# A change to a kernel

A Trainium2 kernel in raw Bass. Each change is traced through the code before it is run; then its result is given, and at the end why.

## The inputs

From the reference program:

~~~python
D_MODEL = 1024
BATCH = 1
SEQ = 512
DEPTH = 2
DEC_BATCH = 8
DEC_SEQ = 4
PAST_LEN = 4096
PAGE_SIZE = 128
MIX_WIDTH = D_MODEL
HEAD_DIM = 64
A_HEADS = 4
A_WIDTH = A_HEADS * HEAD_DIM
A_CHUNK = 128
B_GROUPS = 4
B_WIDTH = MIX_WIDTH // 4
CONV_W = 3
C_HEADS = 8
C_WIDTH = C_HEADS * HEAD_DIM
RET_CHUNK = 128
ROPE_BASE = 10000.0
D_FF = -(-8 * D_MODEL // (3 * 256)) * 256
IN_COLS = 2 * A_WIDTH + 3 * B_WIDTH + 4 * C_WIDTH
EPS = 1e-6
kernel_name = 'hybrid_gmlp_shortconv_retention_step'
_drawn_inputs = setup_inputs
def setup_inputs(seed: int = 0) -> dict:
    key = jax.random.key(seed)
    ks = jax.random.split(key, 24)
    nrm = jax.random.normal
    f32 = jnp.float32
    return {
        'x_prompt': nrm(ks[0], (BATCH, SEQ, D_MODEL), f32),
        'x_sample': nrm(ks[1], (DEC_BATCH, DEC_SEQ, D_MODEL), f32),
        'state_ret': nrm(ks[2], (DEPTH, DEC_BATCH, C_HEADS, HEAD_DIM, HEAD_DIM), f32),
        'state_conv': nrm(ks[3], (DEPTH, DEC_BATCH, CONV_W - 1, B_WIDTH), f32),
        'w_in': nrm(ks[4], (DEPTH, D_MODEL, IN_COLS), f32) * D_MODEL ** -0.5,
        'w_out': nrm(ks[5], (DEPTH, MIX_WIDTH, D_MODEL), f32) * MIX_WIDTH ** -0.5,
        'w_s': nrm(ks[6], (DEPTH, A_HEADS, A_CHUNK, A_CHUNK), f32) * A_CHUNK ** -0.5,
        'b_s': 1.0 + 0.1 * nrm(ks[7], (DEPTH, A_HEADS, A_CHUNK), f32),
        'ln_g': 1.0 + 0.05 * nrm(ks[8], (DEPTH, A_WIDTH), f32),
        'ln_b': 0.02 * nrm(ks[9], (DEPTH, A_WIDTH), f32),
        'conv_w': nrm(ks[10], (DEPTH, CONV_W, B_WIDTH), f32) * CONV_W ** -0.5,
        'g_pre_mix': 1.0 + 0.05 * nrm(ks[11], (DEPTH, D_MODEL), f32),
        'g_post_mix': 1.0 + 0.05 * nrm(ks[12], (DEPTH, D_MODEL), f32),
        'g_pre_ffn': 1.0 + 0.05 * nrm(ks[13], (DEPTH, D_MODEL), f32),
        'g_post_ffn': 1.0 + 0.05 * nrm(ks[14], (DEPTH, D_MODEL), f32),
        'w_gate': nrm(ks[15], (DEPTH, D_MODEL, D_FF), f32) * D_MODEL ** -0.5,
        'w_up': nrm(ks[16], (DEPTH, D_MODEL, D_FF), f32) * D_MODEL ** -0.5,
        'w_down': nrm(ks[17], (DEPTH, D_FF, D_MODEL), f32) * D_FF ** -0.5,
    }
def setup_inputs(seed=0):
    import zlib
    import numpy as np
    out = dict(_drawn_inputs(seed))
    spreads = {}
    factors = {'ln_b': 2.877}
    for name, (base, spread) in spreads.items():
        noise = np.random.default_rng([zlib.crc32(name.encode()), seed]).standard_normal(out[name].shape)
        drawn = base * np.exp(spread * noise) if base else spread * noise
        out[name] = __import__('jax').numpy.asarray(drawn.astype(out[name].dtype))
    for name, factor in factors.items():
        out[name] = (out[name] * factor).astype(out[name].dtype)
    return out
~~~

## The kernel

This version passes the check below. Parts that the changes do not touch are left out, as marked.

~~~python
from contextlib import ExitStack
import numpy as np
import concourse.bass as bass
from concourse import mybir
F32 = mybir.dt.float32
F32R = mybir.dt.float32r
ACT = mybir.ActivationFunctionType
ALU = mybir.AluOpType
P = 128
DEPTH, D, FF = 2, 1024, 2816
SEQ, DB, DS = 512, 8, 4
NS = DB * DS
T = SEQ + NS
H2 = T // 2
CH = 128
NC = SEQ // CH
HEADS, HD, AHEADS = 8, 64, 4
HP = HEADS // 2
# ... lines 19 to 23 left out
K01, K23, V01, V23, Q01, Q23, AV, AU, BB, BC, BX, G01, G23 = range(13)
WIN_COLUMNS = [7, 8, 9, 10, 5, 6, 1, 0, 2, 3, 4, 11, 12]
N_WIN = 2 * len(WIN_COLUMNS)
N_WOUT = 8
N_FFN = 4 * (FF // 256)
DOWN_K = [4, 4, 4, 4, 4, 2]
N_DOWN = 4 * len(DOWN_K)
OUT0, FFN0, DOWN0 = N_WIN, N_WIN + N_WOUT, N_WIN + N_WOUT + N_FFN
UNITS = DOWN0 + N_DOWN
# ... lines 33 to 38 stand in the diff
N_CONST = 576
T_DM, T_DMS, T_COS, T_SIN, T_QD, T_TRIL, T_TRILS = 0, 1024, 1280, 1824, 2368, 3008, 3136
N_TAB = 3168
def tables():
# ... lines 43 to 49 left out
    for hp in range(HP):
# ... lines 51 to 58 left out
    for hp in range(2):
# ... lines 60 to 67 left out
    same = (js[None] // DS == js[:, None] // DS) & (ds_ >= 0)
# ... lines 69 to 75 stand in the diff
    t[:, T_COS:T_COS + T] = np.cos(ang)
    t[:, T_SIN:T_SIN + T] = np.sin(ang) * sign
    qi = np.concatenate([j, js % DS]) + 1.0
    for hp in range(HP):
# ... lines 80 to 85 left out
class Signal:
    def __init__(self, sem, per_layer):
# ... lines 88 to 94 stand in the diff
        self.n += 1
        return self.n
def build(nc, x_prompt, x_sample, state_ret, state_conv, w_in, w_out, w_s, b_s, ln_g, ln_b, conv_w,
# ... lines 98 to 100 left out
    with ctx:
        at = [(nc.sbuf_base + 31) // 32 * 32]
        def sb(name, shape, dt=F32, where=None):
            size = 4 * int(np.prod(shape[1:]))
            if where is None:
                where = at[0]
                at[0] += (size + 31) // 32 * 32
            buf = nc.alloc_sbuf_tensor_at(name, shape, dt, offset=where)
            place[name] = where
            return buf
        place = {}
        cst = sb("cst", [P, N_CONST])
# ... lines 113 to 116 left out
        eps = sb("eps", [P, 1])
# ... lines 118 to 120 left out
        acc = sb("acc", [P, 2, T])
        E = [sb(f"evac{i}", [P, 2, T]) for i in range(2)]
# ... lines 123 to 132 left out
        at[0] = mix0
# ... lines 134 to 136 left out
        qo = sb("qo", [P, HP, T])
# ... lines 138 to 143 stand in the diff
        vexp = sb("vexp", [NS, 4, DB, HD], F32, place["probs"])
        sg = sb("sg", [P, HP, T])
# ... lines 146 to 148 left out
        a_u = sb("a_u", [P, 2, T])
# ... lines 150 to 160 left out
        ws_t = sb("ws_t", [P, AHEADS, CH])
# ... lines 162 to 170 left out
        at[0] = mix0
        xrow = sb("xrow", [P, NC + 1, D])
        ident = cst[:, C_ID:C_ID + P]
        ps = ctx.enter_context(nc.psum_tensor("ps", [P, 8, 512], F32))
        def sem(name):
            return ctx.enter_context(nc.semaphore(name))
        def signal(name, per=0):
            return Signal(sem(name), per)
# ... lines 179 to 189 left out
        tables_landed = signal("tables_landed", 16 * 13)
# ... lines 191 to 200 left out
        post_sq = signal("post_sq", 2 * 8)
# ... lines 202 to 207 left out
        win_done, win_out = signal("win_done", N_WIN // 2), signal("win_out", N_WIN)
        wide_done = signal("wide_done", 8)
        gate_done, gate_out = signal("gate_done", 11), signal("gate_out", 22)
# ... lines 211 to 223 stand in the diff
        z_made, z_last_made, z_rows_made = signal("z_made", 1), signal("z_last_made", 1), signal("z_rows_made", 1)
        b_made = signal("b_made", 1)
        ab_hi_made, ab_lo_made = signal("ab_hi_made", 2), signal("ab_lo_made", 2)
        values_spread, sample_state = signal("values_spread", 2), signal("sample_state", 4)
        silu_g = signal("silu_g", 2)
        c_made, c_hi_made, c_lo_made = signal("c_made", 2), signal("c_hi_made", 2), signal("c_lo_made", 2)
        y_stored = signal("y_stored")
        vec_own = Own(sem("vec_own"), VEC_OWN)
# ... lines 232 to 236 left out
        def alone(eng):
            eng.sem_inc(waits_carried, 1)
        def pair_done(eng, layer, half, done, n, pos, more=0):
# ... lines 240 to 243 left out
        def over(ap, shape):
            return ap.to_broadcast(shape)
        @block.sync
        def _(sp):
            def load(layer, pos, more, src, nk=4):
                s = pos % RING
                sp.wait_ge(w_used[s], USES[s] * layer + pos // RING + more + 1)
                alone(sp)
                sp.dma_start(w_raw[s][:, 0:nk, :], src).then_inc(w_landed[s], 16)
            def part(w, layer, k0, nk, c0):
                rows = w[bass.ds(layer, 1), P * k0:P * (k0 + nk), bass.ds(c0, 256)]
                return rows.rearrange("o (k p) c -> p (o k) c", p=P)
            with sp.Fori(0, DEPTH) as l:
# ... lines 257 to 265 stand in the diff
                            load(l, FFN0 + 2 * i + kh, j, part(w, l, 4 * kh, 4, j * 256))
# ... lines 267 to 270 left out
        def _(pool):
            pool.memset(ones[:], 1.0).then_inc(eps_set, 1)
            pool.memset(eps[:], EPS).then_inc(eps_set, 1)
            pool.dma_start(cst[:], const).then_inc(const_landed, 16)
# ... lines 275 to 319 left out
        def _(pe):
# ... lines 321 to 377 left out
            with pe.Fori(0, DEPTH) as l:
                task = [0]
                def task_done(ins):
                    ins.then_inc(mix_pe.sem, 1)
                    task[0] += 1
                def after(signal, n):
                    pe.wait_ge(signal.sem, signal.at(l, n))
                def setup_weights():
                    pe.wait_ge(tables_landed.sem, tables_landed.at(l, 16 * 13))
# ... lines 387 to 391 left out
                def setup_rows():
                    after(spatial_made, 1)
                    pe.wait_ge(r_pre_made.sem, r_pre_made.at(l, 2))
                    for hp in range(2):
                        pe.matmul(ps[:, 7, CH * hp:CH * hp + CH], cst[0:AHEADS, C_SEL + P * hp:C_SEL + P * hp + P],
# ... lines 397 to 408 stand in the diff
                        transpose(ps[:, bank, P * c:P * c + P], src[:, P * c:P * c + P], ident)
                    task_done(transpose(ps[0:NS, rows_bank, dst_c:dst_c + P], src[:, SEQ:T], ident))
                def turn_k(hp):
                    def free():
                        pe.wait_ge(roped.sem, roped.at(l, hp // 2 + 1))
                        after(*((k_tok_made, hp - 1) if hp >= 2 else (setup_read, 1)))
                    turn(kT[:, hp, :], 4 + hp % 2, P * hp, 6, free)
                def turn_v(hp):
                    def free():
                        pe.wait_ge(win_out.sem, win_out.at(l, 2 * (V01 + hp // 2) + 2))
                        if hp >= 2:
                            after(v_tok_made, hp - 1)
                        else:
                            after(k_tok_made, hp + 3)
                    turn(E[(V01 + hp // 2) % 2][:, hp % 2, :], 4 + hp % 2, P * hp, 7, free)
# ... lines 424 to 444 left out
                def attend(c):
# ... lines 446 to 449 left out
                    else:
# ... lines 451 to 456 stand in the diff
                        pe.matmul(out, v_tok[:, c, HD * h:HD * h + HD], probs[:, c % 2, by_parity(h), :],
# ... lines 458 to 460 left out
                    for h in range(HEADS):
                        rows = slice(HD * (h % 2), HD * (h % 2) + HD)
                        mm = pe.matmul(ps[rows, 7, HD * (h // 2):HD * (h // 2) + HD],
# ... lines 464 to 469 stand in the diff
                        mm = pe.matmul(ps[0:NS, 4 + h % 2, NS * (h // 2):NS * (h // 2) + NS], kT[rows, h // 2, SEQ:T],
                                       qo[rows, h // 2, SEQ:T], start=True, stop=True)
                    return mm
                def attend_s():
# ... lines 474 to 489 left out
                def state_s(r, banks):
                    after(values_spread, r + 1)
                    for i, hp in enumerate((2 * r, 2 * r + 1)):
                        for e in range(2):
                            h = 2 * hp + e
                            mm = pe.matmul(ps[HD * e:HD * e + HD, banks[i], 0:512],
                                           k_tok[0:NS, NC, HD * h:HD * h + HD],
                                           vexp[:, 2 * i + e].rearrange("p b e -> p (b e)"),
                                           start=True, stop=True)
                    task_done(mm)
# ... lines 500 to 518 left out
                def chunk_step(c):
                    def run():
                        attend(c)
                        if c == 0:
                            after(vn_read, 2)
                        elif c == 1:
                            after(mixed_read, 1)
                        elif c == 2:
                            after(mixed_read, 2)
                        if c < NC - 1:
                            task_done(scores(c + 1))
                        else:
                            after(probs_made, 4)
# ... lines 532 to 547 stand in the diff
                        if kh == 0 and pair:
                            pe.wait_ge(win_out.sem, win_out.at(l, 2 * (pair - 1) + half + 1))
                    unit(l, u, 0, range(4 * kh, 4 * kh + 4), from_h, 0, kh == 0, kh == 1,
                         win_done if kh else None, before,
# ... lines 552 to 587 stand in the diff
                        for kh in range(2):
                            def before(half, kh=kh, out=out):
                                if kh == 0:
                                    pe.wait_ge(out.sem, out.at(l, j * 2 + half + 1))
                            part = h_ready(l, 1, kh) if first and i == 0 else (lambda half: None)
                            unit(l, FFN0 + 2 * i + kh, j, range(4 * kh, 4 * kh + 4), from_h, i,
                                 kh == 0, kh == 1, done if kh else None, before, part)
                            if first and i == 0 and kh == 1:
# ... lines 596 to 602 stand in the diff
                    for g in range(2):
                        k0 = 0
                        for i, nk in enumerate(DOWN_K):
# ... lines 606 to 615 stand in the diff
                sum_squares(l, post_acc, 8, post_sum, (0, 1), (7, 8))
# ... lines 617 to 627 left out
        def _(act):
# ... lines 629 to 631 left out
            def split(layer, pos, more=0, nk=4):
                s = pos % RING
                act.wait_ge(w_landed[s], (USES[s] * layer + pos // RING + more + 1) * 16)
                act.activation(w_hi[s][:, 0:nk, :], w_raw[s][:, 0:nk, :], ACT.Copy).then_inc(w_hi_made[s], 1)
# ... lines 636 to 639 left out
            with act.Fori(0, DEPTH) as l:
                def after(signal, n):
                    act.wait_ge(signal.sem, signal.at(l, n))
# ... lines 643 to 662 left out
                def post_pair(norm, pair, gain, group, pos):
                    for half in range(2):
                        n = 8 * norm + 2 * pair + half
                        pair_done(act, l, half, wide_done, 4 * norm + pair + 1, pos)
                        for ct in range(2):
                            k = 2 * pair + ct
                            act.activation(y[:, k, cols(half)], ps[:, 4 * group + 2 * half + ct, 0:H2], ACT.Copy,
                                           scale=prm[:, gain + k:gain + k + 1]).then_inc(y_made.sem, 1)
                        if pair:
                            act.wait_ge(post_acc.sem, post_acc.at(l, n - 1))
                        act.activation(E[0][:, :, cols(half)], bank_pair(group, half), ACT.Square)\
                           .then_inc(post_sq.sem, 1)
                def post_roots(norm):
                    for half in range(2):
                        act.wait_ge(post_sum.sem, post_sum.at(l, 2 * norm + half + 1))
                        act.activation(r_post[:, 0, cols(half)], ps[:, half, 0:H2], ACT.Sqrt,
                                       bias=eps[:, 0:1], scale=1.0 / D).then_inc(post_root.sem, 1)
# ... lines 680 to 685 left out
                def swap(pair, n):
                    act.wait_ge(win_out.sem, win_out.at(l, 2 * pair + 2))
                    if n:
                        act.wait_ge(roped.sem, roped.at(l, n))
                    for qd_ in range(4):
                        to = 32 * (qd_ ^ 1)
# ... lines 692 to 710 stand in the diff
                       .then_inc(ln_rooted.sem, 1)
                for u in range(N_WIN):
                    split(l, u + LEAD)
                    pair, kh = u // 2, u % 2
# ... lines 715 to 722 left out
                    if u == 14:
# ... lines 724 to 735 stand in the diff
                        after(z_made, 1)
                        act.activation(z_last[:, :, 0:2], z_p[:, :, SEQ:SEQ + 2], ACT.Copy)
                        for ct in range(2):
# ... lines 739 to 777 stand in the diff
                pre_norm(1, G_PRE_FFN, updated)
                def ffn_pair(j, first):
# ... lines 780 to 783 left out
                    for half in range(2):
                        act.wait_ge(gate_out.sem, gate_out.at(l, j * 2 + half + 1 + 2))
# ... lines 786 to 816 left out
        def _(vec):
            vec.sem_inc(gate_out.sem, 2)
            vec.sem_inc(up_out.sem, 2)
            def split(layer, pos, more=0, nk=4):
                s = pos % RING
                vec.wait_ge(w_hi_made[s], USES[s] * layer + pos // RING + more + 1)
                vec.tensor_tensor(w_lo[s][:, 0:nk, :], w_raw[s][:, 0:nk, :], w_hi[s][:, 0:nk, :], ALU.subtract)\
                   .then_inc(w_lo_made[s], 1)
# ... lines 825 to 829 left out
            with vec.Fori(0, DEPTH) as l:
                vec_own.n = 0
                def after(signal, n):
                    vec.wait_ge(signal.sem, signal.at(l, n))
                def then(ins):
                    after(vec_own, vec_own.mark(ins))
# ... lines 836 to 864 left out
                def post_add(norm, pair, half):
                    n = 8 * norm + 2 * pair + half
                    vec.wait_ge(post_sq.sem, post_sq.at(l, n + 1) + 4)
                    if pair == 0:
                        vec.tensor_copy(acc[:, :, cols(half)], E[0][:, :, cols(half)]).then_inc(post_acc.sem, 1)
                    else:
                        vec.wait_ge(post_acc.sem, post_acc.at(l, n - 1))
                        vec.tensor_tensor(acc[:, :, cols(half)], acc[:, :, cols(half)], E[0][:, :, cols(half)],
                                          ALU.add).then_inc(post_acc.sem, 1)
# ... lines 874 to 896 left out
                def rope(pair, n, dst):
# ... lines 898 to 901 left out
                    vec.tensor_tensor(out, E[pair % 2][:], cos, ALU.mult)
                    vec.wait_ge(swapped.sem, swapped.at(l, n + 1))
# ... lines 904 to 910 stand in the diff
                            k_tok[:, 0:NC, P * hp + HD * e:P * hp + HD * e + HD],
                            ps[:, 4 + hp % 2, :].rearrange("p (c f) -> p c f", c=NC)[:, :, HD * e:HD * e + HD],
                            kdec[:, e:e + 1], None, ALU.mult)
                    ins.then_inc(k_tok_made.sem, 1)
                    if hp == HP - 1:
                        vec.tensor_tensor(
                            k_tok[0:NS, NC, :].rearrange("p (h d) -> p h d", h=HEADS),
# ... lines 918 to 925 stand in the diff
                def q_decay(c):
                    qdec = tab[:, T_QD:T_QD + 640].rearrange("p (q i) -> p q i", q=HP)
                    vec.tensor_tensor(qd[:], qo[:, :, P * c:P * c + P], qdec[:, :, 0:CH], ALU.mult).then_inc(q_decayed.sem, 1)
                def state_out(c):
                    upd = ps[:, 7, 0:HP * HD].rearrange("p (q e) -> p q e", q=HP)
                    if c == 0:
                        vec.tensor_copy(st_p[:], upd).then_inc(state_made.sem, 1)
                        return
# ... lines 934 to 939 stand in the diff
                    n_own = vec_own.mark(ins)
                    after(vec_own, n_own)
                    alone(vec)
                    for c in chunks:
                        ins = vec.bn_aggr(mv[0:m, c, :], bn[0:m, c, :])
                    ins.then_inc(ln_stats.sem, 1)
# ... lines 946 to 951 left out
                    ins.then_inc(vn_read.sem, 1)
# ... lines 953 to 957 left out
                for u in range(N_WIN):
                    split(l, u + LEAD)
                    pair, kh = u // 2, u % 2
                    if u == 1:
                        recip_pre(0)
                    if kh:
# ... lines 964 to 989 stand in the diff
                                            ps[:, 7, 256 + 2 * DB * ct:256 + 2 * DB * (ct + 1)]
                                            .rearrange("p (b w) -> p b w", w=2))
                        vec.tensor_tensor(ws_s[:], ps[0:NS, 6, 0:NS * AHEADS].rearrange("p (h i) -> p h i", h=AHEADS),
                                               over(tab[0:NS, T_TRILS:T_TRILS + NS].rearrange("p (o i) -> p o i", o=1),
                                                    [NS, AHEADS, NS]), ALU.mult).then_inc(setup_read.sem, 1)
# ... lines 995 to 997 left out
                    if kh and pair in (Q01, Q23):
                        rope(pair, pair - Q01 + 2, qo)
# ... lines 1000 to 1019 stand in the diff
                                                    mixed[:, hp], over(bs[:, hp:hp + 1, :], [P, NC, CH]), ALU.add)
                        ins.then_inc(mixed_read.sem, 1)
# ... lines 1022 to 1035 stand in the diff
                        for ct in range(2):
                            ins = vec.tensor_tensor(z_s[:, ct, :, 2:],
                                                    zi[0][:, ct, SEQ:T].rearrange("p (b t) -> p b t", t=DS),
                                                    zi[1][:, ct, SEQ:T].rearrange("p (b t) -> p b t", t=DS), ALU.mult)
                        ins.then_inc(z_made.sem, 1)
                        after(z_made, 1)
                        out = E[BC % 2]
                        for tap in range(3):
                            for ct in range(2):
# ... lines 1045 to 1048 left out
                                for o, z in pairs:
                                    if tap == 0:
                                        ins = vec.tensor_scalar(o, z, w, None, ALU.mult)
                                    else:
                                        ins = vec.scalar_tensor_tensor(o, z, w, o, ALU.mult, ALU.add)
                            then(ins)
                        vec.tensor_tensor(b_b[:], b_b[:], out[:], ALU.mult).then_inc(b_made.sem, 1)
                        after(ab_hi_made, 1)
                        vec.tensor_tensor(a_lo[:], a_u[:], ab_hi[:, 0:2, :], ALU.subtract).then_inc(ab_lo_made.sem, 1)
# ... lines 1058 to 1064 stand in the diff
                    def expand(r):
# ... lines 1066 to 1070 left out
                        ins.then_inc(values_spread.sem, 1)
                    def state_s_out(r, banks):
                        for i, hp in enumerate((2 * r, 2 * r + 1)):
                            ins = vec.scalar_tensor_tensor(
                                st_s[:, hp].rearrange("p b e -> p (b e)"), st_s[:, hp].rearrange("p b e -> p (b e)"),
# ... lines 1076 to 1108 stand in the diff
                    split(l, FFN0 + 2, j)
                    split(l, FFN0 + 3, j)
# ... lines 1111 to 1116 left out
                    for half in range(2):
                        scaled_out(acc, 1, half, up_out, up_done, j + 1, FFN0 + 3, j)
                        vec.wait_ge(silu_made.sem, silu_made.at(l, j * 2 + half + 1))
                        vec.wait_ge(up_out.sem, up_out.at(l, j * 2 + half + 1 + 2))
                        vec.tensor_tensor(acc[:, :, cols(half)], acc[:, :, cols(half)], E[1][:, :, cols(half)],
                                          ALU.mult).then_inc(f_made.sem, 1)
# ... lines 1123 to 1161 left out
~~~

## The check

Each version is built for the chip and then run in the instruction-level simulator with its race detector on. The run must end, and the outputs must be finite and agree with the reference within bounds. A version can fail by a data race, a semaphore race, a deadlock, NaN or inf, wrong values, a read of memory that it has not written, or a refusal by the build. The simulator fills memory that was never written with NaN and refuses most reads of bytes that still belong to an earlier tile.

## Change 1, to the kernel above

~~~diff
--- before.py
+++ after.py
@@ -33,6 +33,16 @@
 RING = 4
 USES = [sum(1 for u in range(UNITS) if u % RING == s) for s in range(RING)]
 LEAD = 2
+TASKS_AFTER = {
+    1: ["setup_weights"], 2: ["setup_rows"], 3: ["turn_k0"], 4: ["turn_k1"], 5: ["turn_k2"], 6: ["turn_k3"],
+    7: ["turn_v0"], 8: ["turn_v1"], 9: ["turn_v2"], 10: ["turn_v3"], 13: ["scores0"], 14: ["turn_av"],
+    15: ["turn_av_s"], 16: ["chunk0"], 17: ["mix_tokens", "norm_o0"], 18: ["chunk1"],
+    19: ["mix_tokens_s", "norm_o1"], 20: ["chunk2"], 21: ["norm_o2"], 22: ["chunk3"],
+    23: ["attend_s", "norm_o3"], 24: ["norm_o4", "state_s0"], 25: ["state_s1"],
+}
+TASK = {name: n + 1 for n, name in enumerate(t for ts in TASKS_AFTER.values() for t in ts)}
+OUT_ORDER = [(0, 0), (1, 0), (0, 1), (1, 1), (2, 0), (2, 1), (3, 0), (3, 1)]
+OUT_LAST = {2: 0, 3: 1, 5: 2, 7: 3}
 G_PRE_MIX, G_POST_MIX, G_PRE_FFN, G_POST_FFN, CONV = 0, 8, 16, 24, 32
 NPRM = 38
 C_ID, C_BLK, C_CDEC, C_CDECS, C_KDEC, C_KDECS, C_BMASK, C_REP, C_SEL = 0, 128, 256, 260, 264, 272, 280, 288, 320
@@ -69,7 +79,7 @@
     dms = np.where(same[None], np.exp(log_g[:, None, None] * np.maximum(ds_, 0)[None]), 0) * scale
     t[:NS, T_DMS:T_DMS + 256] = dms[order].transpose(1, 0, 2).reshape(NS, -1)
     half = HD // 2
-    inv = f(10000.0) ** (-np.arange(half, dtype=f) / f(half))
+    inv = (10000.0 ** (-np.arange(half) / half)).astype(f)
     pos = np.concatenate([np.arange(SEQ), np.tile(4096 + np.arange(DS), DB)]).astype(f)
     ang = (pos[None] * inv[j % half][:, None]).astype(f)
     sign = np.where((j // half) % 2 == 0, -1.0, 1.0)[:, None]
@@ -88,7 +98,7 @@
         self.sem, self.per, self.n = sem, per_layer, 0
     def at(self, layer, n):
         return layer * self.per + n
-VEC_OWN = 36
+VEC_OWN = 37
 class Own(Signal):
     def mark(self, ins):
         ins.then_inc(self.sem, 1)
@@ -138,6 +148,7 @@
         c_lo = sb("c_lo", [P, HP, T], F32R, place["qo"])
         kT = sb("kT", [P, HP, T])
         qd = sb("qd", [P, HP, CH], F32, place["r_post"])
+        rn = sb("rn", [P, 2, HP, CH], F32, place["acc"])
         qds = sb("qds", [P, HP, NS])
         probs = sb("probs", [P, 2, HEADS, CH])
         ws_in = sb("ws_in", [P, AHEADS, CH], F32, place["probs"])
@@ -211,13 +222,14 @@
         up_done, up_out = signal("up_done", 11), signal("up_out", 22)
         silu_made, f_made = signal("silu_made", 22), signal("f_made", 22)
         f_hi_made, f_lo_made = signal("f_hi_made", 22), signal("f_lo_made", 22)
-        mix_pe = signal("mix_pe", 23)
+        mix_pe = signal("mix_pe", len(TASK))
         swapped = signal("swapped", 4)
         roped = signal("roped", 4)
         v_tok_made, k_tok_made = signal("v_tok_made", 5), signal("k_tok_made", 5)
         spatial_made, setup_read = signal("spatial_made", 1), signal("setup_read", 1)
         probs_made, q_decayed, state_made = signal("probs_made", 5), signal("q_decayed", 4), signal("state_made", 4)
-        o_made, o_squared, o_rooted = signal("o_made", 5), signal("o_squared", 1), signal("o_rooted", 2)
+        o_made, o_squared, o_rooted = signal("o_made", 5), signal("o_squared", 5), signal("o_rooted", 5)
+        o_normed = signal("o_normed", 5)
         ln_stats, ln_rooted = signal("ln_stats", 2), signal("ln_rooted", 2)
         vn_read, vn_made = signal("vn_read", 2), signal("vn_made", 2)
         mixed_read, a_made = signal("mixed_read", 2), signal("a_made", 2)
@@ -257,9 +269,8 @@
                 for i, c in enumerate(WIN_COLUMNS):
                     for kh in range(2):
                         load(l, 2 * i + kh, 0, part(w_in, l, 4 * kh, 4, 256 * c))
-                for c in range(4):
-                    for kh in range(2):
-                        load(l, OUT0 + 2 * c + kh, 0, part(w_out, l, 4 * kh, 4, 256 * c))
+                for n, (c, kh) in enumerate(OUT_ORDER):
+                    load(l, OUT0 + n, 0, part(w_out, l, 4 * kh, 4, 256 * c))
                 with sp.Fori(0, FT // 2) as j:
                     for i, w in enumerate((w_gate, w_up)):
                         for kh in range(2):
@@ -397,12 +408,10 @@
                                   bs_row[:], start=True, stop=True)
                         transpose(ps[:, 7, 256 + 2 * DB * hp:256 + 2 * DB * (hp + 1)],
                                   sc_in[:, P * hp:P * hp + P], ident[0:2 * DB, 0:2 * DB])
-                    for h in range(AHEADS):
-                        for b in range(DB):
-                            mm = pe.matmul(ps[0:NS, 6, NS * h + DS * b:NS * h + DS * b + DS],
-                                           cst[0:DS, C_REP:C_REP + NS], ws_t[0:DS, h, 0:DS],
-                                           start=True, stop=True)
-                    task_done(mm)
+                    first = ws_t[0:DS, :, 0:DS].rearrange("p h (o t) -> p h o t", o=1)
+                    task_done(pe.matmul(ps[0:NS, 6, 0:AHEADS * NS].rearrange("p (h b t) -> p h b t", h=AHEADS, t=DS),
+                                        cst[0:DS, C_REP:C_REP + NS], over(first, [DS, AHEADS, DB, DS]),
+                                        start=True, stop=True))
                 def turn(src, bank, dst_c, rows_bank, free):
                     free()
                     for c in range(NC):
@@ -451,6 +460,7 @@
                         after(q_decayed, c)
                         after(state_made, c)
                         after(o_made, c)
+                        after(o_rooted, c)
                     for h in range(HEADS):
                         rows = slice(HD * (h % 2), HD * (h % 2) + HD)
                         out = ps[rows, 6, P * (h // 2):P * (h // 2) + P]
@@ -464,6 +474,14 @@
                                        k_tok[:, c, HD * h:HD * h + HD], v_tok[:, c, HD * h:HD * h + HD],
                                        start=True, stop=True)
                     return mm
+                def norm_o(c):
+                    n = HP * CH if c < NC else HP * NS
+                    after(o_squared, c + 1)
+                    after(state_made, min(c + 1, NC))
+                    if c == NC:
+                        after(o_rooted, NC)
+                    task_done(pe.matmul(ps[:, 7, 0:n], cst[:, C_BLK:C_BLK + P],
+                                        rn[:, c % 2].rearrange("p q i -> p (q i)")[:, 0:n], start=True, stop=True))
                 def scores_s():
                     for h in range(HEADS):
                         rows = slice(HD * (h % 2), HD * (h % 2) + HD)
@@ -532,16 +550,16 @@
                             alone(pe)
                             task_done(scores_s())
                     return run
-                tasks = {
-                    0: setup_weights, 1: setup_rows,
-                    3: lambda: turn_k(0), 4: lambda: turn_k(1), 5: lambda: turn_k(2), 6: lambda: turn_k(3),
-                    7: lambda: turn_v(0), 8: lambda: turn_v(1), 9: lambda: turn_v(2), 10: lambda: turn_v(3),
-                    13: first_scores, 14: turn_av, 15: turn_av_s,
-                    16: chunk_step(0), 17: mix_tokens, 18: chunk_step(1), 19: mix_tokens_s,
-                    20: chunk_step(2), 22: chunk_step(3), 23: attend_s,
-                    24: lambda: state_s(0, (4, 5)),
-                    25: lambda: state_s(1, (6, 7)),
-                }
+                tasks = {"setup_weights": setup_weights, "setup_rows": setup_rows, "scores0": first_scores,
+                         "turn_av": turn_av, "turn_av_s": turn_av_s, "mix_tokens": mix_tokens,
+                         "mix_tokens_s": mix_tokens_s, "attend_s": attend_s,
+                         "state_s0": lambda: state_s(0, (4, 5)), "state_s1": lambda: state_s(1, (6, 7))}
+                for n in range(4):
+                    tasks[f"turn_k{n}"] = lambda n=n: turn_k(n)
+                    tasks[f"turn_v{n}"] = lambda n=n: turn_v(n)
+                    tasks[f"chunk{n}"] = chunk_step(n)
+                for n in range(NC + 1):
+                    tasks[f"norm_o{n}"] = lambda n=n: norm_o(n)
                 for u in range(N_WIN):
                     pair, kh = u // 2, u % 2
                     def before(half, u=u, pair=pair, kh=kh):
@@ -552,36 +570,25 @@
                          h_ready(l, 0, kh) if pair == 0 else (lambda half: None))
                     if u == 1:
                         sum_squares(l, pre_acc, 0, pre_sum, (7, 6), (6, 8))
-                        tasks[0]()
-                        tasks[1]()
-                    elif u in tasks and u > 1:
-                        tasks[u]()
-                after(o_squared, 1)
-                after(sample_state, 4)
-                pe.wait_ge(win_out.sem, win_out.at(l, N_WIN))
-                for hp in range(HP):
-                    pe.matmul(ps[:, 4 + hp, 0:SEQ], cst[:, C_BLK:C_BLK + P], E[hp // 2][:, hp % 2, 0:SEQ],
-                              start=True, stop=True)
-                    mm = pe.matmul(ps[:, 0, NS * hp:NS * hp + NS], cst[:, C_BLK:C_BLK + P],
-                                   E[hp // 2][:, hp % 2, SEQ:T], start=True, stop=True)
-                task_done(mm)
-                assert task[0] == mix_pe.per, task[0]
-                after(o_rooted, 2)
-                alone(pe)
-                with pe.Fori(0, 2) as it:
-                    for g in range(2):
-                        for kh in range(2):
-                            def before(half, g=g, kh=kh):
-                                if kh == 0:
-                                    pe.wait_ge(post_sq.sem, post_sq.at(l, it * 4 + 2 * g + half) + 1)
-                            if g == 0 and kh == 0:
-                                after(ab_hi_made, 2)
-                                after(ab_lo_made, 2)
-                            if g == 0 and kh == 1:
-                                after(c_hi_made, 2)
-                                after(c_lo_made, 2)
-                            unit(l, OUT0 + 2 * g + kh, it, range(4 * kh, 4 * kh + 4), from_mix, g,
-                                 kh == 0, kh == 1, wide_done if kh else None, before)
+                    for name in TASKS_AFTER.get(u, []):
+                        tasks[name]()
+                        assert task[0] == TASK[name]
+                for n, (pair, kh) in enumerate(OUT_ORDER):
+                    def before(half, pair=pair, kh=kh):
+                        if kh == 0:
+                            pe.wait_ge(post_sq.sem, post_sq.at(l, 2 * pair + half) + 1)
+                    if n == 0:
+                        pe.wait_ge(win_out.sem, win_out.at(l, N_WIN))
+                        after(ab_hi_made, 2)
+                        after(ab_lo_made, 2)
+                    if n == 1:
+                        after(sample_state, 4)
+                        after(o_rooted, 5)
+                    if n == 2:
+                        after(c_hi_made, 2)
+                        after(c_lo_made, 2)
+                    unit(l, OUT0 + n, 0, range(4 * kh, 4 * kh + 4), from_mix, pair % 2,
+                         kh == 0, kh == 1, wide_done if kh else None, before)
                 sum_squares(l, post_acc, 0, post_sum, (0, 1), (7, 8))
                 def ffn_pair(j, first):
                     for i, (done, out) in enumerate(((gate_done, gate_out), (up_done, up_out))):
@@ -596,7 +603,6 @@
                                 sum_squares(l, pre_acc, 8, pre_sum, (4, 5), (6, 8))
                                 pe.wait_ge(pre_root.sem, pre_root.at(l, 4))
                 ffn_pair(0, True)
-                alone(pe)
                 with pe.Fori(1, FT // 2) as j:
                     ffn_pair(j, False)
                 with pe.Fori(0, 2) as it:
@@ -606,10 +612,11 @@
                             def before(half, g=g, i=i):
                                 if i == 0:
                                     pe.wait_ge(post_sq.sem, post_sq.at(l, it * 4 + 8 + 2 * g + half) + 1)
-                            if g == 0 and i == 0:
-                                pe.wait_ge(f_lo_made.sem, f_lo_made.at(l, 22))
-                                pe.wait_ge(gate_out.sem, gate_out.at(l, 24))
-                                pe.wait_ge(up_out.sem, up_out.at(l, 24))
+                            if g == 0:
+                                pe.wait_ge(f_lo_made.sem, f_lo_made.at(l, min(22, 4 * i + 4)))
+                            if i == 0:
+                                out = up_out if g else gate_out
+                                pe.wait_ge(out.sem, out.at(l, 24))
                             unit(l, DOWN0 + 6 * g + i, it * 3, range(k0, k0 + nk), from_f, g,
                                  i == 0, i == len(DOWN_K) - 1, wide_done if i == len(DOWN_K) - 1 else None, before)
                             k0 += nk
@@ -692,19 +699,28 @@
                         ins = act.activation(acc[to:to + 32], E[pair % 2][32 * qd_:32 * qd_ + 32], ACT.Copy)
                     ins.then_inc(swapped.sem, 1)
                 def v_tok_out(hp):
-                    after(mix_pe, 7 + hp)
+                    after(mix_pe, TASK[f"turn_v{hp}"])
                     act.activation(v_tok[:, 0:NC, P * hp:P * hp + P],
                                    ps[:, 4 + hp % 2, :].rearrange("p (c f) -> p c f", c=NC), ACT.Copy)\
                        .then_inc(v_tok_made.sem, 1)
                     if hp == HP - 1:
                         act.activation(v_tok[0:NS, NC, :], ps[0:NS, 7, :], ACT.Copy).then_inc(v_tok_made.sem, 1)
-                def o_out(c, task):
-                    after(mix_pe, task)
+                def o_out(c):
+                    after(mix_pe, TASK[f"chunk{c}" if c < NC else "attend_s"])
+                    m = CH if c < NC else NS
+                    o = ps[:, 6, 0:HP * m].rearrange("p (q i) -> p q i", q=HP)
+                    if c >= 2:
+                        after(o_normed, c - 1)
+                    squares = rn[:, c % 2].rearrange("p q i -> p (q i)")[:, 0:HP * m]
+                    act.activation(squares, ps[:, 6, 0:HP * m], ACT.Square).then_inc(o_squared.sem, 1)
                     if c:
                         after(q_decayed, c)
-                    act.activation(qo[:, :, P * c:P * c + P],
-                                   ps[:, 6, :].rearrange("p (q i) -> p q i", q=HP), ACT.Copy)\
-                       .then_inc(o_made.sem, 1)
+                    act.activation(qo[:, :, CH * c:CH * c + m], o, ACT.Copy).then_inc(o_made.sem, 1)
+                def o_root(c):
+                    after(mix_pe, TASK[f"norm_o{c}"])
+                    n = HP * (CH if c < NC else NS)
+                    act.activation(rn[:, c % 2].rearrange("p q i -> p (q i)")[:, 0:n], ps[:, 7, 0:n], ACT.Sqrt,
+                                   bias=eps[:, 0:1]).then_inc(o_rooted.sem, 1)
                 def ln_root(m, chunks, n):
                     after(ln_stats, n)
                     act.activation(rstd[0:m, chunks], mv[0:m, chunks, 1], ACT.Sqrt, bias=eps[0:m, 0:1])\
@@ -724,12 +740,11 @@
                         ln_root(P, slice(0, NC), 1)
                     if u == 15:
                         ln_root(NS, slice(NC, NC + 1), 2)
-                    if u == 16:
-                        o_out(0, 14)
-                    if u == 18:
-                        o_out(1, 16)
+                    if u in (16, 18, 20, 22):
+                        o_out((u - 16) // 2)
+                    if u in (17, 19, 21, 23):
+                        o_root((u - 17) // 2)
                     if u == 20:
-                        o_out(2, 18)
                         after(a_made, 2)
                         act.activation(ab_hi[:, 0:2, :], a_u[:], ACT.Copy).then_inc(ab_hi_made.sem, 1)
                     if u == 21:
@@ -739,39 +754,23 @@
                             ins = act.activation(z_last[:, ct, 2:].rearrange("p (b w) -> p b w", w=2),
                                                  z_s[:, ct, :, DS:DS + 2], ACT.Copy)
                         ins.then_inc(z_last_made.sem, 1)
-                    if u == 22:
-                        o_out(3, 19)
                     if u == 23:
-                        after(mix_pe, 20)
-                        after(q_decayed, 4)
-                        act.activation(qo[:, :, SEQ:T], ps[:, 6, 0:HP * NS].rearrange("p (q i) -> p q i", q=HP),
-                                       ACT.Copy).then_inc(o_made.sem, 1)
+                        o_out(NC)
                         after(b_made, 1)
                         act.activation(ab_hi[:, 2:4, :], b_b[:], ACT.Copy).then_inc(ab_hi_made.sem, 1)
+                    if u == 24:
+                        o_root(NC)
                     if kh and pair in (G01, G23):
                         act.wait_ge(win_out.sem, win_out.at(l, 2 * pair + 2))
                         act.activation(sg[:, 2 * (pair - G01):2 * (pair - G01) + 2, :],
                                                        E[pair % 2][:], ACT.Silu).then_inc(silu_g.sem, 1)
-                after(silu_g, 2)
-                after(o_made, 5)
-                act.activation(E[0][:], qo[:, 0:2, :], ACT.Square)
-                act.activation(E[1][:], qo[:, 2:4, :], ACT.Square).then_inc(o_squared.sem, 1)
-                after(mix_pe, 23)
-                for hp in range(HP):
-                    act.activation(E[hp // 2][:, hp % 2, 0:SEQ], ps[:, 4 + hp, :], ACT.Sqrt, bias=eps[:, 0:1])
-                    ins = act.activation(E[hp // 2][:, hp % 2, SEQ:T], ps[:, 0, NS * hp:NS * hp + NS],
-                                         ACT.Sqrt, bias=eps[:, 0:1])
-                    if hp % 2:
-                        ins.then_inc(o_rooted.sem, 1)
                 for i in range(2):
                     after(c_made, i + 1)
                     act.activation(c_hi[:, 2 * i:2 * i + 2, :], qo[:, 2 * i:2 * i + 2, :], ACT.Copy).then_inc(c_hi_made.sem, 1)
-                for pair in range(4):
-                    for kh in range(2):
-                        split(l, OUT0 + 2 * pair + kh + LEAD)
-                    if pair == 0:
-                        after(c_lo_made, 2)
-                    post_pair(0, pair, G_POST_MIX, pair % 2, OUT0 + 2 * pair + 1)
+                for n in range(N_WOUT):
+                    split(l, OUT0 + n + LEAD)
+                    if n in OUT_LAST:
+                        post_pair(0, OUT_LAST[n], G_POST_MIX, OUT_LAST[n] % 2, OUT0 + n)
                 post_roots(0)
                 def updated(pair, half):
                     act.wait_ge(x_updated.sem, x_updated.at(l, 4 * (pair // 2) + 2 * half + pair % 2 + 1))
@@ -904,7 +903,7 @@
                     then(vec.tensor_tensor(acc[:], acc[:], sin, ALU.mult))
                     vec.tensor_tensor(out, out, acc[:], ALU.add).then_inc(roped.sem, 1)
                 def k_tok_out(hp):
-                    after(mix_pe, 3 + hp)
+                    after(mix_pe, TASK[f"turn_k{hp}"])
                     kdec = cst[:, C_KDEC + 2 * hp:C_KDEC + 2 * hp + 2]
                     for e in range(2):
                         ins = vec.tensor_scalar(
@@ -918,8 +917,8 @@
                             ps[0:NS, 6, :].rearrange("p (h d) -> p h d", h=HEADS),
                             over(cst[0:NS, C_KDECS:C_KDECS + HEADS].rearrange("p (h o) -> p h o", o=1),
                                  [NS, HEADS, HD]), ALU.mult).then_inc(k_tok_made.sem, 1)
-                def probs_out(c, task):
-                    after(mix_pe, task)
+                def probs_out(c):
+                    after(mix_pe, TASK[f"chunk{c - 1}" if c else "scores0"])
                     vec.tensor_tensor(probs[:, c % 2].rearrange("p h i -> p (h i)"),
                                            ps[:, 4:6, :].rearrange("p b i -> p (b i)"),
                                            tab[:, T_DM:T_DM + 1024], ALU.mult).then_inc(probs_made.sem, 1)
@@ -934,6 +933,14 @@
                     dec = over(cst[:, C_CDEC:C_CDEC + HP].rearrange("p (q o) -> p q o", o=1), [P, HP, HD])
                     then(vec.tensor_tensor(st_p[:], st_p[:], dec, ALU.mult))
                     vec.tensor_tensor(st_p[:], st_p[:], upd, ALU.add).then_inc(state_made.sem, 1)
+                def o_norm(c):
+                    m = CH if c < NC else NS
+                    r = rn[:, c % 2].rearrange("p q i -> p (q i)")[:, 0:HP * m]
+                    oo = qo[:, :, CH * c:CH * c + m]
+                    after(o_rooted, c + 1)
+                    then(vec.reciprocal(r, r))
+                    vec.tensor_tensor(oo, oo, r.rearrange("p (q i) -> p q i", q=HP), ALU.mult)\
+                       .then_inc(o_normed.sem, 1)
                 def layer_norm(chunks, src, m, n):
                     for c in chunks:
                         ins = vec.bn_stats(bn[0:m, c, :], src(c))
@@ -964,26 +971,26 @@
                         if pair in (V01, V23):
                             vec.wait_ge(swapped.sem, swapped.at(l, pair - V01 + 1))
                         if pair in (Q01, Q23):
-                            after(mix_pe, 8 + 2 * (pair - Q01))
+                            after(mix_pe, TASK["turn_v1" if pair == Q01 else "turn_v3"])
                         if pair == AV:
                             vec.wait_ge(swapped.sem, swapped.at(l, 3))
                         if pair == BC:
                             vec.wait_ge(swapped.sem, swapped.at(l, 4))
                         if pair == BX:
-                            after(mix_pe, 13)
+                            after(mix_pe, TASK["turn_av_s"])
                         dst = {AU: a_u, BB: b_b}.get(pair, E[pair % 2])
                         for half in range(2):
                             scaled_out(dst, 0, half, win_out, win_done, pair + 1, 2 * pair + 1)
                         vec.wait_ge(win_out.sem, win_out.at(l, 2 * pair + 2))
-                    if u == 1:
+                    if u == 2:
                         vec.wait_ge(tables_landed.sem, tables_landed.at(l, 16 * 13))
                         vec.wait_ge(z_zeroed.sem, z_zeroed.at(l, 1))
-                        after(mix_pe, 1)
+                        after(mix_pe, TASK["setup_weights"])
                         vec.tensor_tensor(ws_t[:], ps[:, 4, :].rearrange("p (h i) -> p h i", h=AHEADS),
                                                over(tab[:, T_TRIL:T_TRIL + P].rearrange("p (o i) -> p o i", o=1),
                                                     [P, AHEADS, CH]), ALU.mult).then_inc(spatial_made.sem, 1)
                         vec.tensor_copy(ln[:].rearrange("p a c -> p (a c)"), ps[:, 5, :])
-                        after(mix_pe, 2)
+                        after(mix_pe, TASK["setup_rows"])
                         vec.tensor_copy(bs[:].rearrange("p a c -> p (a c)"), ps[:, 7, 0:256])
                         for ct in range(2):
                             vec.tensor_copy(z_s[:, ct, :, 0:2],
@@ -1000,20 +1007,22 @@
                     if 3 <= u <= 6:
                         k_tok_out(u - 3)
                     if u == 13:
-                        probs_out(0, 11)
+                        probs_out(0)
                     if u == 14:
-                        after(mix_pe, 12)
+                        after(mix_pe, TASK["turn_av"])
                         layer_norm(range(NC), lambda c: ps[:, 6 + c // 2, 256 * (c % 2):256 * (c % 2) + 256], P, 1)
                     if u == 15:
-                        after(mix_pe, 13)
+                        after(mix_pe, TASK["turn_av_s"])
                         layer_norm(range(NC, NC + 1), lambda c: ps[0:NS, 4, 0:AW], NS, 2)
                     if u in (16, 18, 20):
                         c = (u - 16) // 2
-                        probs_out(c + 1, (14, 16, 18)[c])
+                        probs_out(c + 1)
                         q_decay(c + 1)
                         state_out(c)
+                    if u in (17, 19, 21, 23):
+                        o_norm((u - 17) // 2)
                     if u == 17:
-                        after(mix_pe, 15)
+                        after(mix_pe, TASK["mix_tokens"])
                         mixed = ps[:, 4:6, :].rearrange("p h (c i) -> p h c i", c=NC)
                         for hp in range(2):
                             ins = vec.tensor_tensor(E[1][:, hp, 0:SEQ].rearrange("p (c i) -> p c i", c=NC),
@@ -1022,14 +1031,14 @@
                         after(mixed_read, 1)
                         vec.tensor_tensor(a_u[:, :, 0:SEQ], a_u[:, :, 0:SEQ], E[1][:, :, 0:SEQ], ALU.mult).then_inc(a_made.sem, 1)
                     if u == 19:
-                        after(mix_pe, 17)
+                        after(mix_pe, TASK["mix_tokens_s"])
                         for hp in range(2):
-                            ins = vec.tensor_tensor(acc[:, hp, 0:NS].rearrange("p (b t) -> p b t", t=DS),
+                            ins = vec.tensor_tensor(E[0][:, hp, 0:NS].rearrange("p (b t) -> p b t", t=DS),
                                                     ps[:, 4, NS * hp:NS * hp + NS].rearrange("p (b t) -> p b t", t=DS),
                                                     over(bs[:, hp:hp + 1, 0:DS], [P, DB, DS]), ALU.add)
                         ins.then_inc(mixed_read.sem, 1)
                         after(mixed_read, 2)
-                        vec.tensor_tensor(a_u[:, :, SEQ:T], a_u[:, :, SEQ:T], acc[:, :, 0:NS], ALU.mult).then_inc(a_made.sem, 1)
+                        vec.tensor_tensor(a_u[:, :, SEQ:T], a_u[:, :, SEQ:T], E[0][:, :, 0:NS], ALU.mult).then_inc(a_made.sem, 1)
                     if u == 21:
                         zi = [E[BC % 2], E[BX % 2]]
                         vec.tensor_tensor(z_p[:, :, 2:], zi[0][:, :, 0:SEQ], zi[1][:, :, 0:SEQ], ALU.mult)
@@ -1058,7 +1067,7 @@
                         qdec = tab[:, T_QD:T_QD + 640].rearrange("p (q i) -> p q i", q=HP)
                         vec.tensor_tensor(qds[:], qo[:, :, SEQ:T], qdec[:, :, CH:CH + NS], ALU.mult).then_inc(q_decayed.sem, 1)
                     if u == 22:
-                        after(mix_pe, 19)
+                        after(mix_pe, TASK["chunk3"])
                         state_out(3)
                         vec.tensor_tensor(probs_s[:].rearrange("p (e q) i -> p e (q i)", e=2), ps[0:NS, 4:6, 0:HP * NS],
                                           tab[0:NS, T_DMS:T_DMS + 256].rearrange("p (e r) -> p e r", e=2), ALU.mult).then_inc(probs_made.sem, 1)
@@ -1076,33 +1085,32 @@
                                 cst[:, C_CDECS + hp:C_CDECS + hp + 1], ps[:, banks[i], 0:512], ALU.mult, ALU.add)
                             ins.then_inc(sample_state.sem, 1)
                     if u == 23:
-                        after(mix_pe, 20)
+                        after(mix_pe, TASK["attend_s"])
                         vec.tensor_copy(z_rows[:], ps[0:2 + 2 * DB, 5, 0:BW]).then_inc(z_rows_made.sem, 1)
                         expand(0)
                         after(ab_hi_made, 2)
                         vec.tensor_tensor(b_lo[:], b_b[:], ab_hi[:, 2:4, :], ALU.subtract).then_inc(ab_lo_made.sem, 1)
                     if u == 24:
-                        after(mix_pe, 21)
+                        o_norm(NC)
+                        after(mix_pe, TASK["state_s0"])
                         expand(1)
                         state_s_out(0, (4, 5))
                     if u == 25:
-                        after(mix_pe, 22)
+                        after(mix_pe, TASK["state_s1"])
                         state_s_out(1, (6, 7))
                 for i in range(2):
-                    after(o_rooted, i + 1)
+                    after(silu_g, i + 1)
                     oo = qo[:, 2 * i:2 * i + 2, :]
-                    then(vec.reciprocal(E[i][:], E[i][:]))
-                    then(vec.tensor_tensor(oo, oo, E[i][:], ALU.mult))
                     vec.tensor_tensor(oo, oo, sg[:, 2 * i:2 * i + 2, :], ALU.mult).then_inc(c_made.sem, 1)
                 for i in range(2):
                     after(c_hi_made, i + 1)
                     vec.tensor_tensor(c_lo[:, 2 * i:2 * i + 2, :], qo[:, 2 * i:2 * i + 2, :],
                                       c_hi[:, 2 * i:2 * i + 2, :], ALU.subtract).then_inc(c_lo_made.sem, 1)
-                for pair in range(4):
-                    for kh in range(2):
-                        split(l, OUT0 + 2 * pair + kh + LEAD)
+                for n in range(N_WOUT):
+                    split(l, OUT0 + n + LEAD)
                     for half in range(2):
-                        post_add(0, pair, half)
+                        if n in OUT_LAST:
+                            post_add(0, OUT_LAST[n], half)
                 update(0)
                 pre_norm(1, G_PRE_FFN)
                 def ffn_pair(j, first):
~~~

### Trace

1. Hunks in order.
 - `TASKS_AFTER`, `TASK`, `OUT_ORDER`, `OUT_LAST`: new tables; `setup_rows` moves to u=2.
 - `inv`: computed in float64, then cast.
 - `VEC_OWN` 37; `rn` [128,2,4,128] placed on `acc`.
 - `mix_pe`, `o_squared`, `o_rooted`, `o_normed` counts.
 - `w_out` loads reordered; one matmul replaces 32 in bank 6; `attend` waits `o_rooted`.
 - `norm_o` (bank 7), the task table, a straight `w_out` loop, one `alone(pe)` gone, finer down-projection waits.
 - ScalarE: `o_out` adds a Square, `o_root` is new, the closing root block goes.
 - VectorE: `o_norm`, setup at u=2, scratch `E[0]` at u=19, a shorter closing loop.

2. Counts. Tasks: one at u=1, nine at u=2..10, then 13, 14, 15, 16 give 14; 17 adds 2 (16), 18 gives 17, 19 gives 19, 20 gives 20, 21 gives 21, 22 gives 22, 23 gives 24, 24 gives 26, 25 gives 27. `len(TASK)` is 27. `then` loses 2×2 in the closing loop and gains 5 in `o_norm`: 36−4+5 = 37.

3. Space and shape of `rn`: 2·4·128 = 1024 floats against `acc` 2·544 = 1088, so it fits. Chunk 4 uses 4·32 = 128 columns, and `qo` ends at 512+32 = 544.

4. Is `acc` still live at u=16? Its earlier use is `rope`, whose last add increments `roped`. The score matmuls consume roped q, and `o_out(0)` waits for `chunk0`; the exact wait in `first_scores` is left out. The u=19 scratch was the other use and moves to `E[0]`. After the mix, `post_add` writes `acc` on VectorE behind its wait on `post_sq`; ScalarE issues that Square after its waits on `c_made`, which VectorE raises on instructions later than `o_norm(4)`.

5. `rn` slots. `o_out(2)` rewrites slot 0 after `after(o_normed, 1)`, the end of `o_norm(0)`. `o_out(4)` waits `o_normed` 3, the end of `o_norm(2)`. `o_root(c)` overwrites its slot after `norm_o(c)` has read it, through `TASK[f"norm_o{c}"]`. The slots are held correctly.

6. Bank 7. `attend(0)` writes 0:256, `state_out(0)` reads it and increments `state_made`; `norm_o(0)` waits `state_made` 1 before writing 512 columns. `o_root(0)` reads; `attend(1)` waits `o_rooted` 1. For c=3, `norm_o` waits `state_made` 4. For c=4 it adds `o_rooted` 4. Does `state_s(1, (6, 7))` overwrite a bank that `o_root(4)` or `o_out(4)` still reads? It waits `values_spread` 2, raised by `expand(1)`, which VectorE issues at u=24 after `o_norm(NC)` waited `o_rooted` 5. The ScalarE read of bank 6 stands earlier in that strict FIFO.

7. Bank 6 for each chunk: Square and Copy both read it, Square first; `o_made` is on the Copy and `after(o_made, c)` guards the next `attend`. `o_norm` writes `qo` after `o_rooted`, a later ScalarE instruction than the Copy, so the copied chunk is there.

8. Deadlock, middle trip u=17: PE runs unit 17, `mix_tokens`, `norm_o0`. `norm_o0` needs `o_squared` 1 (ScalarE u=16) and `state_made` 1 (VectorE u=16). ScalarE `o_root(0)` follows, then VectorE `o_norm(0)`, then the mixed read. PE unit 18 needs `win_out` of pair 8, raised earlier in VectorE's u=17. Nothing circular.

9. Last trips. At u=23 PE runs `attend_s` then `norm_o3`; `o_squared` 4 comes from ScalarE u=22. ScalarE then does `o_root(3)`, `o_out(4)` with `o_normed` 3 (VectorE u=21). At u=24 `norm_o4` precedes `state_s0`, and VectorE does `o_norm(4)` before waiting for `state_s0`. The order agrees on all three engines.

10. The removed closing waits. Does the final multiply by `sg` read `qo` before `o_norm(4)` has landed? VectorE has no `after(o_normed, 5)`, but at u=25 it waits `win_out` at 26, raised by its own later `scaled_out`, and `state_s1`, which depends on `expand(1)`. `silu_g` i+1 covers `sg`.

11. `E[0]` at u=19: it held AV (pair 6), read by `turn_av_s`, task 13; VectorE waits `mix_tokens_s`, task 18. BX refills it at u=21. `after(mixed_read, 2)` stands between write and multiply.

12. `w_out`. n=0 writes banks 0-3 after `win_out` 26. n=1 writes banks 4-7 after `sample_state` 4 and `o_rooted` 5. n=2 reads c after `c_hi_made` and `c_lo_made`. `OUT_LAST` {2:0, 3:1, 5:2, 7:3} matches the kh=1 positions. Pair 2 half 0 waits `post_sq` 4+1 = 5, with the initial 4 the first square of pair 0. ScalarE splits OUT0+4 at n=2 before `post_pair(0)`, so the ring advances. The dropped ScalarE `c_lo_made` wait is implied by `wide_done` 1, since PE n=2 waited for it.

13. Down projection: chunk i reads f tiles through 4i+3, pairs through j=2i+1, hence 4i+4 increments; the last is min(22, 24). For g=0 all six chunks precede g=1. Banks 0-3 wait `gate_out` 24, banks 4-7 `up_out` 24, both counted with the initial 2.

14. The setup matmul: K=4, output 4·8·4 = 128 columns in the same order NS·h+DS·b+t, moving operand with a zero step over b. It fits one bank and `spatial_made` covers `ws_t`.

15. Setup at u=2. PE `setup_weights` at u=1; VectorE raises `spatial_made` at u=2; `setup_rows` follows unit 2; `turn_k0` at u=3 waits `setup_read`. No cycle. However, does `rope` of K01 run at u=1 on `tab` without the `tables_landed` wait now moved to u=2? The K rope call (995 to 997), the head of `rope` (898 to 901) and the load of `tab` are left out; whether `tab` belongs to those 13 loads is not printed. It stays open, the largest risk.

16. `inv` differs by a rounding; at position 4100 the angle moves by about 1e-4 rad, small. Removing `alone(pe)` leaves the `pre_root` wait itself in place.

17. Forecast: no printed line yields a fault, so a pass is favoured. The riskiest printed access is `norm_o` in bank 7, closed by `after(state_made, min(c + 1, NC))` and `after(o_rooted, c)`. If it fails, a data race on `tab` at the first rope is the likeliest form.

Verdict before the run: it passes the check (chance of passing: 66 in 100).

### Result

The version failed with a data race.

~~~text
RaceCondition: Single-core race (core 0)
READ(tab_78) without proper synchronization with prior op WRITE(tab_78) that updates tables_landed to 16, but this READ only waited on tables_landed >= 0. The prior op is SDMA packets on SWDGE queue 0 (qPoolDynamic) engines 0,1,2,3,4,5,6,7,8,9,10,11,12,13,14,15 (#11 on engine 0).
Prior Instruction I-658 :  PL DMACopy out=[dt.float32@tab_78_set:[[3168, 128], [1, 3168]]] in=[dt.float32@in_table_set:[[3168, 128], [1, 3168]]] queue=qPoolDynamic mode=Copy oob_is_err=True cce_op=AluOpType.bypass single_packet=False ant_dge_precooked=False  update:S[tables_landed]+=16
Current Instruction I-5186 : DVE TensorTensor wait:S[win_out]>=R[DVE_tmp_5181] out=[dt.float32@kT_83_set:[[2176, 128], [1, 1088]]] in=[dt.float32@evac0_59_set:[[1088, 128], [1, 1088]], dt.float32@tab_78_set+1280:[[3168, 128], [0, 2], [1, 544]]] op=AluOpType.mult 
~~~

## Trying a fix

Step 15 left this open. `DVE TensorTensor` I-5186, which reads `tab` at offset 1280 (`T_COS`) and writes `kT`, is the first `cos` product in `rope`. It waited only on `tables_landed` >= 0, while DMA I-658 writes `tab` and raises that semaphore to 16. The VectorE wait must stand at u=1, before this product.

~~~diff
--- before.py
+++ after.py
@@ -983,6 +983,7 @@
                             scaled_out(dst, 0, half, win_out, win_done, pair + 1, 2 * pair + 1)
                         vec.wait_ge(win_out.sem, win_out.at(l, 2 * pair + 2))
+                    if u == 1:
+                        vec.wait_ge(tables_landed.sem, tables_landed.at(l, 16 * 13))
                     if u == 2:
-                        vec.wait_ge(tables_landed.sem, tables_landed.at(l, 16 * 13))
                         vec.wait_ge(z_zeroed.sem, z_zeroed.at(l, 1))
                         after(mix_pe, TASK["setup_weights"])
~~~

The wait for all 13 loads again precedes the first rope, and the u=2 reads of `tab` follow it on VectorE. Setup itself stays at u=2. PE already waits for the same count in `setup_weights`, so no new dependency on later work and no new semaphore count arises. The remaining risk is a fault that this early stop hid, in the `rn` slots or in left-out waits that relied on the old setup or task positions. Chance of passing: 77 in 100.

The patched version passed the check.

The run confirms that the race on `tab` is gone and that no further fault was hidden in this check; the patched version was not run on a chip. The patch cures the fault. It gives up only the later place of this wait; the setup work stays at u=2. The `rope` call is left out, so its trip u=1 was a guess that the run bears out. "must stand at u=1" is too narrow: a wait for that count anywhere earlier on VectorE in the same layer, or in `rope` directly before the `cos` product, would also serve.

## Why change 1 failed

The rule is from the Trainium skill's DMA page: only the full completion count says that the data has landed, so a reader must be ordered after it, here by a wait. Before the change, that wait stood in VectorE's u=1 block, ahead of the left-out lines where the call of `rope` for K01 most likely stands.

On a chip nothing in the printed lines orders that load before the multiply, so stale bytes could be read in place of the cosines; how often is not run.

The trace in hindsight. Step 15 asked the right question and then left it open because the call, the head of `rope` and the load were left out. Step 17 forecast a pass.

The printed lines allowed more. `rope(pair, pair - Q01 + 2, qo)` under `kh and pair in (Q01, Q23)` uses counts 2 and 3 of `roped = signal("roped", 4)`, so K01 and K23 likely take 0 and 1. `turn_k(0)` at u=3 waits `roped` 1, while u=2 has `kh` 0, so the K01 rope likely belongs to u=1. `T_COS` is an offset in the table that `T_TRIL` also indexes, and the setup block waited `tables_landed` before reading `tab[:, T_TRIL:T_TRIL + P]`. The moved wait was the only wait on `tables_landed` printed on VectorE.

Step 10 holds: `o_norm(NC)` is issued at u=24, before the `scaled_out` at u=25 that raises `win_out` to 26, and the patched version keeps those lines. Step 1 miscounts: the diff removes two `alone(pe)` calls, one before the old `w_out` loop and one after `ffn_pair(0, True)`; this has no part in the failure.

To carry over. When a block moves to a later loop trip and carries a DMA wait with it, list every reader of the loaded buffer on that engine between the old and the new place, including helpers called in the old trip, and check that each still follows that wait, or another one that orders it after the full count.
